# A change to a kernel

A Trainium2 kernel in Tile. Each change is traced through the code before it is run; then its result is given, and at the end why.

## The inputs

From the reference program:

~~~python
D_MODEL = 1024
BATCH = 1
SEQ = 512
DEPTH = 2
MIX_WIDTH = D_MODEL
CONV_CH = MIX_WIDTH // 2
CONV_GROUPS = 8
CONV_K = 31
DIFF_WIDTH = MIX_WIDTH - CONV_CH
HEAD_DIM = 64
N_DIFF_HEADS = DIFF_WIDTH // (2 * HEAD_DIM)
D_FF = 2816
NUM_BUCKETS = 32
MAX_DISTANCE = 128
BLOCK_Q = 128
EPS = 1e-6
IN_COLS = 2 * CONV_CH + 3 * DIFF_WIDTH
kernel_name = "hybrid_conformer_conv_diffattn_macaron"
_drawn_inputs = setup_inputs
def setup_inputs(seed: int = 0) -> dict:
    key = jax.random.key(seed)
    ks = jax.random.split(key, 24)
    f32 = jnp.float32
    def nrm(k, shape, scale):
        return jax.random.normal(k, shape, f32) * scale
    def gain(k, shape):
        return 1.0 + 0.02 * jax.random.normal(k, shape, f32)
    L = DEPTH
    return {
        "x": jax.random.normal(ks[0], (BATCH, SEQ, D_MODEL), f32),
        "rel_bias": nrm(ks[1], (NUM_BUCKETS, N_DIFF_HEADS), 0.5),
        "ffn1_norm": gain(ks[2], (L, D_MODEL)),
        "ffn1_w_gate": nrm(ks[3], (L, D_MODEL, D_FF), D_MODEL ** -0.5),
        "ffn1_w_up": nrm(ks[4], (L, D_MODEL, D_FF), D_MODEL ** -0.5),
        "ffn1_w_down": nrm(ks[5], (L, D_FF, D_MODEL), D_FF ** -0.5),
        "mix_norm": gain(ks[6], (L, D_MODEL)),
        "w_in": nrm(ks[7], (L, D_MODEL, IN_COLS), D_MODEL ** -0.5),
        "conv_w": nrm(ks[8], (L, CONV_K, CONV_CH), CONV_K ** -0.5),
        "conv_b": nrm(ks[9], (L, CONV_CH), 0.02),
        "conv_norm": gain(ks[10], (L, CONV_CH)),
        "q_norm": gain(ks[11], (L, HEAD_DIM)),
        "k_norm": gain(ks[12], (L, HEAD_DIM)),
        "lambda_q1": nrm(ks[13], (L, HEAD_DIM), 0.1),
        "lambda_k1": nrm(ks[14], (L, HEAD_DIM), 0.1),
        "lambda_q2": nrm(ks[15], (L, HEAD_DIM), 0.1),
        "lambda_k2": nrm(ks[16], (L, HEAD_DIM), 0.1),
        "subln_norm": gain(ks[17], (L, 2 * HEAD_DIM)),
        "w_out": nrm(ks[18], (L, MIX_WIDTH, D_MODEL), MIX_WIDTH ** -0.5),
        "ffn2_norm": gain(ks[19], (L, D_MODEL)),
        "ffn2_w_gate": nrm(ks[20], (L, D_MODEL, D_FF), D_MODEL ** -0.5),
        "ffn2_w_up": nrm(ks[21], (L, D_MODEL, D_FF), D_MODEL ** -0.5),
        "ffn2_w_down": nrm(ks[22], (L, D_FF, D_MODEL), D_FF ** -0.5),
    }
def setup_inputs(seed=0):
    import zlib
    import numpy as np
    out = dict(_drawn_inputs(seed))
    spreads = {}
    factors = {'ffn1_norm': 4.381,
     'conv_norm': 16.654,
     'q_norm': 5.292,
     'k_norm': 6.567,
     'lambda_q1': 2.735,
     'subln_norm': 15.885,
     'ffn2_norm': 6.408}
    for name, (base, spread) in spreads.items():
        noise = np.random.default_rng([zlib.crc32(name.encode()), seed]).standard_normal(out[name].shape)
        drawn = base * np.exp(spread * noise) if base else spread * noise
        out[name] = __import__('jax').numpy.asarray(drawn.astype(out[name].dtype))
    for name, factor in factors.items():
        out[name] = (out[name] * factor).astype(out[name].dtype)
    return out
~~~

## The kernel

This version passes the check below. Parts that the changes do not touch are left out, as marked.

~~~python
import math
from contextlib import ExitStack
import numpy as np
import concourse.bass as bass
import concourse.tile as tile
from concourse import mybir
from concourse._compat import with_exitstack
from concourse.masks import make_identity
F32 = mybir.dt.float32
F32R = mybir.dt.float32r
I32 = mybir.dt.int32
AF = mybir.ActivationFunctionType
ALU = mybir.AluOpType
AX = mybir.AxisListType
P = 128
DEPTH = 2
SEQ = 512
DM = 1024
KT = DM // P
NT = SEQ // P
DFF = 2816
FT = DFF // P
HALF = FT // 2
CC = 512
CT = CC // P
TAPS = 31
PAD = TAPS - 1
HEADS = 4
HD = 64
VD = 2 * HD
NBUCKET = 32
MAXDIST = 128
EPS = 1e-6
MASK = -1e30
RLEN = 640
STATS_AT = 5
HS = SEQ // 2
PARTS = ((0, 6), (6, 8), (14, 8))
PLAIN = PARTS[0][1]
SPACE = 392
POOL_TAPS = (TAPS, 0, 0, 10)
_COLS = [
    ("ffn1_norm", KT), ("mix_norm", KT), ("ffn2_norm", KT), ("conv_w", CT * TAPS),
    ("conv_b", CT), ("conv_norm", CT), ("q_norm", 1), ("k_norm", 1), ("subln_norm", 1),
]
_AT, NPAR = {}, 0
for _n, _w in _COLS:
    _AT[_n] = NPAR
    NPAR += _w
def lambda_init(layer):
    return 0.8 - 0.6 * math.exp(-0.3 * layer)
@with_exitstack
def trunk(ctx: ExitStack, tc: tile.TileContext, xt, par, lamv, relb, onehot,
          gu1, dn1, wag, wqkv, wout, gu2, dn2, out):
    nc = tc.nc
    V, S, G, T = nc.vector, nc.scalar, nc.gpsimd, nc.tensor
    const = ctx.enter_context(tc.tile_pool(name="const", bufs=1))
    small = ctx.enter_context(tc.tile_pool(name="small", bufs=2))
    act = ctx.enter_context(tc.tile_pool(name="act", bufs=1))
    wp = ctx.enter_context(tc.tile_pool(name="wp", bufs=1))
    tmp = ctx.enter_context(tc.tile_pool(name="tmp", bufs=2))
    psum = ctx.enter_context(tc.tile_pool(name="psum", bufs=1, space=bass.MemoryType.PSUM))
    dram = ctx.enter_context(tc.tile_pool(name="dram", bufs=1, space=bass.MemoryType.DRAM))
    def f32(ap):
        return ap.bitcast(F32)
    BANKS = {"mm": 2, "sc": 2, "po": 2, "tp": 1, "y": 1}
    def bank(tag, name):
        return psum.tile([P, 512], F32, tag=tag, name=name, bufs=BANKS[tag])
    RING = {"wraw": 5, "whi": 4, "wlo": 4, "wraw2": 2, "whi2": 2, "wlo2": 2}
    def ring(tag, n=1024):
        dt = F32 if "raw" in tag else F32R
        return wp.tile([P, n], dt, tag=tag, name=tag, bufs=RING[tag])
    def parts_of(raw, hi, lo, eng=None):
        S.activation(hi, raw, AF.Copy)
        (eng or V).tensor_tensor(out=lo, in0=raw, in1=f32(hi), op=ALU.subtract)
    def chunk(src, eng=None):
        raw, hi, lo = ring("wraw"), ring("whi"), ring("wlo")
        nc.sync.dma_start(raw, src)
        parts_of(raw, hi, lo, eng)
        return hi, lo
    def gather(src, blocks, eng=None):
        raw, hi, lo = ring("wraw"), ring("whi"), ring("wlo")
        n = 0
        while n < len(blocks):
            (half, b), w = blocks[n], 1
            while (b + w) % 8 and n + w < len(blocks) and blocks[n + w] == (half, b + w):
                w += 1
            c = b % 8
            nc.sync.dma_start(raw[:, n * P : (n + w) * P], src[half, b // 8][:, c * P : (c + w) * P])
            n += w
        c = slice(0, len(blocks) * P)
        parts_of(raw[:, c], hi[:, c], lo[:, c], eng)
        return hi, lo
    def sums(g, u):
        h = slice(0, 512), slice(512, 1024)
        w = {}
        def give(name, t, n, raw):
            w[name] = tuple(p[:, h[n]] for p in t)
            parts_of(raw, *w[name])
        whole = ring("wraw")
        nc.sync.dma_start(whole, g)
        two = ring("wraw")
        nc.sync.dma_start(two[:, h[0]], g[:, h[0]])
        nc.sync.dma_start(two[:, h[1]], u[:, h[1]])
        u2 = ring("wraw2", 512)
        nc.sync.dma_start(u2, u[:, h[1]])
        nc.gpsimd.dma_start(
            two.rearrange("p (b c) -> p b c", b=2), u[:, h[0]].unsqueeze(1).broadcast_to([P, 2, 512]), accum_op=ALU.add
        )
        more = ring("wraw")
        G.tensor_tensor(more[:, h[0]], two[:, h[1]], whole[:, h[0]], op=ALU.add)
        G.tensor_tensor(more[:, h[1]], more[:, h[0]], whole[:, h[1]], op=ALU.add)
        t = ring("whi"), ring("wlo")
        parts_of(whole, *t)
        for n, name in enumerate(("g1", "g2")):
            w[name] = tuple(p[:, h[n]] for p in t)
        t = ring("whi"), ring("wlo")
        give("u2u1", t, 0, two[:, h[1]])
        give("g1u2u1", t, 1, more[:, h[0]])
        give("u2", (ring("whi2", 512), ring("wlo2", 512)), 0, u2)
        t = ring("whi"), ring("wlo")
        give("all", t, 0, more[:, h[1]])
        give("g1u1", t, 1, two[:, h[0]])
        return w
    def mm3(ps, w, x, start, stop, pin=False):
        (wh, wl), (xh, xl) = w, x
        first = T.matmul(ps, wh, xh, start=start, stop=False)
        if pin:
            tc.keep_in_program_order(first)
        T.matmul(ps, wh, xl, start=False, stop=False)
        T.matmul(ps, wl, xh, start=False, stop=stop)
    x = act.tile([P, KT, SEQ], F32, tag="x", name="x")
    acth = act.tile([P, KT, SEQ], F32R, tag="acth", name="acth")
    actl = act.tile([P, KT, SEQ], F32R, tag="actl", name="actl")
    pars = []
    for l in range(DEPTH):
        pt = const.tile([P, NPAR], F32, tag=f"par{l}", name=f"par{l}")
        pars.append(pt)
    for l in range(DEPTH):
        nc.scalar.dma_start(pars[l], par[l])
    lead = [[ring("wraw"), ring("whi"), ring("wlo")] for _ in range(4)]
    for half in range(2):
        h, kk = slice(half * 512, (half + 1) * 512), range(half * KT // 2, (half + 1) * KT // 2)
        nc.sync.dma_start(x[:, kk[0], :], xt[kk[0]])
        for n, (raw, hi, lo) in enumerate(lead):
            nc.sync.dma_start(raw[:, h], gu1[0, n // 2, n % 2][:, h])
            parts_of(raw[:, h], hi[:, h], lo[:, h])
        for k in kk[1:]:
            nc.sync.dma_start(x[:, k, :], xt[k])
    lead = [[tuple(t[1:]) for t in lead[2 * m : 2 * m + 2]] for m in range(2)]
    ident = const.tile([P, P], F32, tag="ident", name="ident")
    make_identity(nc, ident)
    ones = const.tile([P, P], F32, tag="ones", name="ones")
    G.memset(ones, 1.0)
    ones_r = const.tile([P, P + SPACE], F32R, tag="ones_r", name="ones_r")[:, :P]
    V.tensor_scalar(ones_r, ones, 1.0, None, op0=ALU.mult)
    mhalf = const.tile([P, 16], F32, tag="mhalf", name="mhalf")
    G.memset(mhalf, -0.5)
    def col(l, name, i=0):
        c = _AT[name] + i
        return pars[l][:, c : c + 1]
    def rsqrt(v, n, use=""):
        y = small.tile([P, n], F32, tag=f"rs_y{n}{use}", name="rs_y")
        G.tensor_tensor(y, v, mhalf[:, :n], op=ALU.pow)
        return y
    def rows_rstd(s, dim, use="", pin=False):
        ps = bank("y", "ps_rows")
        for j in range(NT):
            mm = T.transpose(ps[:, j * P : (j + 1) * P], s[:, j * P : (j + 1) * P], ident)
            if pin:
                tc.keep_in_program_order(mm)
        v = small.tile([P, NT], F32, tag=f"rowv{use}", name="rowv")
        V.tensor_reduce(v, ps.rearrange("p (j c) -> p j c", j=NT), axis=AX.X, op=ALU.add)
        V.tensor_scalar(v, v, 1.0 / dim, EPS, op0=ALU.mult, op1=ALU.add)
        return rsqrt(v, NT, use), v
    def spread(rc, tag, pin=False, split=False):
        parts, dt, left = [rc], F32, ones
        if split:
            hi = small.tile([P, NT], F32R, tag="rc_hi", name="rc_hi")
            V.tensor_scalar(hi, rc, 1.0, None, op0=ALU.mult)
            lo = small.tile([P, NT], F32, tag="rc_lo", name="rc_lo")
            V.tensor_tensor(lo, rc, f32(hi), op=ALU.subtract)
            parts, dt, left = [f32(hi), lo], F32R, ones_r
        ps = bank("y", "ps_spread")
        for n, part in enumerate(parts):
            dg = tmp.tile([P, NT, P], dt, tag=("diag", "sq")[n], name="diag", bufs=1 + n)
            V.tensor_tensor(
                dg, ident.unsqueeze(1).broadcast_to([P, NT, P]),
                part.unsqueeze(2).broadcast_to([P, NT, P]), op=ALU.mult,
            )
            mm = T.matmul(ps, left, dg.rearrange("p j c -> p (j c)"), start=n == 0, stop=n == len(parts) - 1)
            if pin:
                tc.keep_in_program_order(mm)
        r = act.tile([P, SEQ], F32, tag=tag, name=tag)
        S.activation(r, ps, AF.Copy)
        return r
    class Prep:
        def __init__(self, l, gain):
            self.l, self.gain = l, gain
            self.hi, self.lo = acth, actl
            self.s = tmp.tile([P, SEQ], F32, tag="ssum", name="ssum", bufs=1)
        def tile(self, k):
            g = col(self.l, self.gain, k)
            S.activation(self.hi[:, k, :], x[:, k, :], AF.Copy, scale=g)
            V.scalar_tensor_tensor(
                self.lo[:, k, :], x[:, k, :], g, f32(self.hi[:, k, :]), op0=ALU.mult, op1=ALU.subtract
            )
            if k == 0:
                S.activation(self.s, x[:, k, :], AF.Square)
            else:
                sq = tmp.tile([P, SEQ], F32, tag="sq", name="sq")
                S.activation(sq, x[:, k, :], AF.Square)
                G.tensor_tensor(self.s, self.s, sq, op=ALU.add)
        def __getitem__(self, k):
            return self.hi[:, k, :], self.lo[:, k, :]
    def wpart(w, b, n=P):
        return w[0][:, b * n : (b + 1) * n], w[1][:, b * n : (b + 1) * n]
    def products(pr, w, ps, i, pin=False):
        for k in range(KT):
            mm3(ps, wpart(w[i], k), pr[k], k == 0, k == KT - 1, pin=pin and k == 0)
    def lead_products(pr, w, ps):
        for k in range(KT):
            for n in range(2):
                for i in range(2):
                    mm3(ps[n][i], wpart(w[n][i], k), pr[k], k == 0, k == KT - 1)
        rc, v = rows_rstd(pr.s, DM)
        return rc, v, spread(rc, "rb", split=True)
    def first_products(pr, w, ps, early=False):
        if not early:
            rc, v = rows_rstd(pr.s, DM)
            r = spread(rc, "rb", split=True)
        for k in range(KT):
            if early and k == STATS_AT:
                rc, v = rows_rstd(pr.s, DM, pin=True)
            for i in range(2):
                mm3(ps[0][i], wpart(w[0][i], k), pr[k], k == 0, k == KT - 1, pin=early and k in (0, STATS_AT))
        for i in range(2):
            for k in range(KT):
                if early and i == 0 and k == STATS_AT:
                    r = spread(rc, "rb", pin=True)
                mm3(ps[1][i], wpart(w[1][i], k), pr[k], k == 0, k == KT - 1, pin=early and k in (0, STATS_AT))
        return rc, v, r
    def pair_banks(turn):
        tag = ("sc", "po", "mm")[turn % 3]
        return [bank(tag, "ps_pair") for _ in range(2)]
    class Halves:
        def __init__(self, fp, pr, r):
            self.th = fp.tile([P, 3, KT // 2, HS], F32R, tag="th", name="th")
            self.tl = fp.tile([P, 3, KT // 2, HS], F32R, tag="tl", name="tl")
            self.whole = []
            free = [(fp, tag, 1) for tag in ("hh6", "hh7", "hl6", "hl7")]
            free += [(wp, tag, 2) for tag in ("whi2", "wlo2") for _ in range(2)]
            a, b = slice(0, HS), slice(HS, SEQ)
            for j in range(KT // 2):
                for k in (j, j + KT // 2):
                    pool, tag, bufs = free.pop()
                    h = pool.tile([P, SEQ], F32, tag=tag, name="hn", bufs=bufs)
                    V.scalar_tensor_tensor(h, x[:, k, :], col(pr.l, pr.gain, k), r, op0=ALU.mult, op1=ALU.mult)
                    self.whole.append((k, h))
                (_, ha), (_, hb) = self.whole[-2:]
                t = fp.tile([P, 3, HS], F32, tag="ht", name="ht", bufs=2)
                V.tensor_tensor(t[:, 1], hb[:, b], ha[:, b], op=ALU.subtract)
                V.tensor_tensor(ha[:, b], ha[:, a], ha[:, b], op=ALU.subtract)
                V.scalar_tensor_tensor(t[:, 0], ha[:, b], -1.0, hb[:, b], op0=ALU.mult, op1=ALU.subtract)
                V.scalar_tensor_tensor(t[:, 2], t[:, 0], -1.0, hb[:, a], op0=ALU.mult, op1=ALU.subtract)
                S.activation(self.th[:, :, j, :], t, AF.Copy)
                V.tensor_tensor(self.tl[:, :, j, :], t, f32(self.th[:, :, j, :]), op=ALU.subtract)
        def settle(self):
            for k, h in self.whole:
                S.activation(acth[:, k, :], h, AF.Copy)
                V.tensor_tensor(actl[:, k, :], h, f32(acth[:, k, :]), op=ALU.subtract)
        def get(self, name):
            if name[0] == "t" and name != "t1":
                n = int(name[1]) - 2
                return lambda j: (self.th[:, n, j, :], self.tl[:, n, j, :])
            k0, c = {"b11": (0, 0), "t1": (0, HS), "b21": (KT // 2, 0), "b22": (KT // 2, HS)}[name]
            return lambda j: (acth[:, k0 + j, c : c + HS], actl[:, k0 + j, c : c + HS])
    def seven(halves, w, banks, fp, before, last):
        a, d = banks[0][:, :HS], banks[0][:, HS:]
        b, c = banks[1][:, :HS], banks[1][:, HS:]
        two = banks[1].rearrange("p (n c) -> p n c", n=2)
        keep = fp.tile([P, 4, HS], F32, tag="gn", name="keep", bufs=2)
        g = keep[:, 0::2]
        def go(ps, wt, xt, first=False):
            at = halves.get(xt)
            for j in range(KT // 2):
                (wh, wl), (xh, xl) = wpart(w[wt], j), at(j)
                for i, (l, r) in enumerate(((wh, xh), (wh, xl), (wl, xh))):
                    mm = T.matmul(ps, l, r, start=first and i == j == 0, stop=False, skip_group_check=True)
                    if i == j == 0:
                        tc.keep_in_program_order(mm)
        go(c, "u2u1", "t1", first=True)
        S.activation(keep[:, 3], c, AF.Copy)
        go(d, "u2", "t4", first=True)
        before()
        go(a, "g1", "b11")
        S.activation(keep[:, :2], banks[0].rearrange("p (n c) -> p n c", n=2), AF.Copy)
        go(b, "g2", "b21")
        if not last:
            go(c, "all", "b22")
        go(a, "g1u2u1", "t2")
        S.activation(keep[:, 2], a, AF.Copy)
        if last:
            go(c, "all", "b22")
        V.tensor_tensor(two, two, g, op=ALU.add)
        S.activation(g, two, AF.Silu)
        def rest():
            go(a, "g1u1", "t3")
            V.tensor_tensor(d, a, keep[:, 3], op=ALU.add)
            V.tensor_tensor(a, a, keep[:, 1], op=ALU.add)
            us = banks[0].rearrange("p (n c) -> p n c", n=2)
            V.scalar_tensor_tensor(us, us, -1.0, g, op0=ALU.mult, op1=ALU.mult)
            return banks[0]
        return rest
    def ffn(pr, gu, dn, after, lead=None, aside=None):
        with tc.tile_pool(name="ffn", bufs=1) as fp:
            r = halves = None
            for m0, many in PARTS:
                hh, held, late = [], [], []
                def gated(n, us):
                    hi = fp.tile([P, SEQ], F32R, tag=f"hh{n}", name="hh")
                    lo = fp.tile([P, SEQ], F32R, tag=f"hl{n}", name="hl")
                    S.activation(hi, us, AF.Copy)
                    V.tensor_tensor(lo, us, f32(hi), op=ALU.subtract)
                    hh.append((hi, lo))
                def finish():
                    if late:
                        n, rest = late.pop()
                        gated(n, rest())
                for mm in range(many):
                    m = m0 + mm
                    if m == 4 and aside:
                        aside()
                    if m >= PLAIN:
                        w = sums(gu[m, 0], gu[m, 1])
                        late.append((mm, seven(halves, w, pair_banks(m), fp, finish, mm == many - 1)))
                        continue
                    w = lead[m] if lead and m < 2 else [chunk(gu[m, 0]), chunk(gu[m, 1])]
                    held.append((mm, w, pair_banks(m)))
                    if m == 0:
                        continue
                    if m == 1:
                        first = lead_products if lead else first_products
                        _, _, r = first(pr, [h[1] for h in held], [h[2] for h in held])
                    else:
                        for i in range(2):
                            products(pr, w, held[-1][2][i], i)
                    for n, _, ps in held:
                        gs = fp.tile([P, 2, SEQ], F32, tag="gn", name="gs", bufs=2)
                        us = gs[:, 1]
                        V.tensor_tensor(gs[:, 0], ps[0], r, op=ALU.mult)
                        S.activation(gs[:, 0], gs[:, 0], AF.Silu)
                        V.tensor_tensor(us, ps[1], r, op=ALU.mult)
                        V.tensor_tensor(us, us, gs[:, 0], op=ALU.mult)
                        gated(n, us)
                    held = []
                    if m == 1:
                        halves = Halves(fp, pr, r)
                finish()
                if m0 == 0:
                    halves.settle()
                blocks = [divmod(m0 + kk, HALF) for kk in range(many)]
                blocks = [(half, m * HALF + f) for m in range(KT) for half, f in blocks]
                w = None
                for m in range(KT):
                    ps = bank(("sc", "po", "mm")[(m0 + many + m) % 3], "ps_d")
                    for kk in range(many):
                        b = m * many + kk
                        if b % 8 == 0:
                            w = gather(dn, blocks[b : b + 8])
                        mm3(ps, wpart(w, b % 8), hh[kk], kk == 0, kk == many - 1)
                    V.scalar_tensor_tensor(x[:, m, :], ps, 0.5, x[:, m, :], op0=ALU.mult, op1=ALU.add)
                    if m0 + many == FT:
                        after(m)
    bias = const.tile([P, HEADS, SEQ], F32, tag="bias", name="bias")
    def make_bias():
        ext = small.tile([NBUCKET + 1, HEADS], F32, tag="relb", name="relb", bufs=1)
        V.memset(ext, MASK)
        nc.gpsimd.dma_start(ext[:NBUCKET, :], relb)
        d1 = dram.tile([HEADS, RLEN], F32, tag="d1", name="d1")
        for a, n in ((0, 512), (512, RLEN - 512)):
            oh = tmp.tile([P, SEQ], F32, tag="sq", name="oneh")[: NBUCKET + 1, :n]
            nc.gpsimd.dma_start(oh, onehot[:, a : a + n])
            row = tmp.tile([P, SEQ], F32, tag="sq", name="brow")[:HEADS, :n]
            ps = bank("tp", "ps_bias")
            T.matmul(ps[:HEADS, :n], ext, oh, start=True, stop=True)
            V.tensor_scalar(row, ps[:HEADS, :n], -1.0, None, op0=ALU.mult)
            nc.gpsimd.dma_start(d1[:, a : a + n], row)
        d2 = dram.tile([HEADS, P, RLEN], F32, tag="d2", name="d2")
        nc.gpsimd.dma_start(d2, d1.unsqueeze(1).broadcast_to([HEADS, P, RLEN]))
        skew = bass.AP(d2.tensor, d2.offset + P - 1, [[RLEN - 1, P], [P * RLEN, HEADS], [1, SEQ]])
        nc.gpsimd.dma_start(bias, skew)
    nlam, gq, gsub, ghalf = [], [], [], []
    def make_scalars():
        for l in range(DEPTH):
            lv = tmp.tile([P, SEQ], F32, tag="sq", name="lamv")[:, : 4 * HD].rearrange("p (n d) -> p n d", n=4)
            nc.gpsimd.dma_start(lv, lamv[l].partition_broadcast(P))
            pr = tmp.tile([P, SEQ], F32, tag="sq", name="lamp")[:, : 2 * HD].rearrange("p (n d) -> p n d", n=2)
            V.tensor_tensor(pr[:, 0, :], lv[:, 0, :], lv[:, 1, :], op=ALU.mult)
            V.tensor_tensor(pr[:, 1, :], lv[:, 2, :], lv[:, 3, :], op=ALU.mult)
            d = small.tile([P, 2], F32, tag="lamd", name="lamd", bufs=1)
            V.tensor_reduce(d, pr, axis=AX.X, op=ALU.add)
            e = small.tile([P, 2], F32, tag="lame", name="lame", bufs=1)
            S.activation(e, d, AF.Exp)
            nl = const.tile([P, 1], F32, tag=f"nlam{l}", name=f"nlam{l}")
            V.scalar_tensor_tensor(nl, e[:, 1:2], -lambda_init(l), e[:, 0:1], op0=ALU.add, op1=ALU.subtract)
            nlam.append(nl)
            g = const.tile([P, 2], F32, tag=f"gq{l}", name=f"gq{l}")
            V.memset(g, 0.0)
            for m in range(2):
                d = slice(m * HD, (m + 1) * HD)
                V.scalar_tensor_tensor(
                    g[d, m : m + 1], col(l, "q_norm")[d], -math.sqrt(HD), col(l, "k_norm")[d],
                    op0=ALU.mult, op1=ALU.mult,
                )
            gq.append(g)
            g = const.tile([P, 1], F32, tag=f"gsub{l}", name=f"gsub{l}")
            V.tensor_scalar(g, col(l, "subln_norm"), math.sqrt(VD) * (1.0 - lambda_init(l)), None, op0=ALU.mult)
            gsub.append(g)
            g = const.tile([P, CT], F32, tag=f"ghalf{l}", name=f"ghalf{l}")
            c = _AT["conv_norm"]
            V.tensor_scalar(g, pars[l][:, c : c + CT], 0.5, None, op0=ALU.mult)
            ghalf.append(g)
            c = _AT["conv_w"]
            V.tensor_scalar(pars[l][:, c : c + CT * TAPS], pars[l][:, c : c + CT * TAPS], 0.5, None, op0=ALU.mult)
    def mixer(l, pr, after):
        with tc.tile_pool(name="mix", bufs=1) as mp, tc.tile_pool(name="mt", bufs=2) as mt:
            us = [None] * CT
            row = {}
            turn = iter(range(12))
            held = []
            def conv_in(c):
                w = [chunk(wag[l, c, i], V if c < 3 else G) for i in range(2)]
                held.append((c, w, pair_banks(next(turn))))
                if c == 0:
                    return
                if c == 1:
                    row["c"], v, row["b"] = first_products(
                        pr, [h[1] for h in held], [h[2] for h in held], early=True
                    )
                    row["eps"] = small.tile([P, NT], F32, tag="rowe", name="rowe")
                    V.tensor_scalar(row["eps"], v, HD * EPS, None, op0=ALU.mult)
                    S.activation(small.tile([P, NT], F32, tag="rowx", name="rowx"), row["eps"], AF.Exp)
                else:
                    for i in range(2):
                        products(pr, w, held[-1][2][i], i)
                for n, _, ps in held:
                    gl = mt.tile([P, SEQ], F32, tag="gl", name="gl", bufs=1)
                    V.tensor_tensor(gl, ps[1], row["b"], op=ALU.mult)
                    S.activation(gl, gl, AF.Tanh, scale=0.5)
                    al = ps[0]
                    V.scalar_tensor_tensor(al, gl, 1.0, al, op0=ALU.add, op1=ALU.mult)
                    u = mp.tile([P, PAD + SEQ], F32, tag="u", name="u", bufs=4)
                    G.memset(u[:, :PAD], 0.0)
                    V.tensor_tensor(u[:, PAD:], al, row["b"], op=ALU.mult)
                    us[n] = u
                held.clear()
            qz = mp.tile([P, 2, HEADS, SEQ], F32, tag="qz", name="qz")
            kt = mp.tile([P, HEADS, SEQ], F32, tag="kt", name="kt")
            vv = mp.tile([P, NT, HEADS, VD], F32, tag="vv", name="vv")
            wts, qns = {}, {}
            def project(which, pair):
                if pair == 0:
                    wts[which] = [chunk(wqkv[l, which, kc], G) for kc in range(KT // 2)]
                w = wts[which]
                js = (2 * pair, 2 * pair + 1)
                ps = pair_banks(next(turn))
                for k in range(KT):
                    wh, wl = wpart(w[k // 2], k % 2, 512)
                    xh, xl = pr[k]
                    for n, j in enumerate(js):
                        t = slice(j * P, (j + 1) * P)
                        T.matmul(ps[n], xh[:, t], wh, start=k == 0, stop=False)
                        T.matmul(ps[n], xh[:, t], wl, start=False, stop=False)
                        T.matmul(ps[n], xl[:, t], wh, start=False, stop=k == KT - 1)
                ep = row["eps"][:, js[0] : js[1] + 1].unsqueeze(2).broadcast_to([P, 2, 8])
                ss = bank("tp", "ps_ss")[:, :16].rearrange("p (j g) -> p j g", j=2)
                for n, j in enumerate(js):
                    sq = tmp.tile([P, SEQ], F32, tag="sq", name="sq")
                    S.activation(sq, ps[n], AF.Square)
                    V.tensor_reduce(ss[:, n, :], sq.rearrange("p (g d) -> p g d", d=HD), axis=AX.X, op=ALU.add)
                v = small.tile([P, 2, 8], F32, tag="qkv", name="qkv", bufs=2)
                V.tensor_tensor(v, ss, ep, op=ALU.add)
                rq = rsqrt(v.rearrange("p j g -> p (j g)"), 16).rearrange("p (j g) -> p j g", j=2)
                for n, j in enumerate(js):
                    qn = mt.tile([P, SEQ], F32, tag="e0", name="qn", bufs=4)
                    V.tensor_tensor(
                        qn.rearrange("p (g d) -> p g d", d=HD), ps[n].rearrange("p (g d) -> p g d", d=HD),
                        rq[:, n, :].unsqueeze(2).broadcast_to([P, 8, HD]), op=ALU.mult,
                    )
                    qns[which, j] = qn, ps[n]
            def project_values(j):
                if 2 not in wts:
                    wts[2] = [chunk(wqkv[l, 2, kc], G) for kc in range(KT // 2)]
                t = slice(j * P, (j + 1) * P)
                ps = bank("mm", "ps_v")
                for k in range(KT):
                    wh, wl = wpart(wts[2][k // 2], k % 2, 512)
                    xh, xl = pr[k]
                    T.matmul(ps, xh[:, t], wh, start=k == 0, stop=False)
                    T.matmul(ps, xh[:, t], wl, start=False, stop=False)
                    T.matmul(ps, xl[:, t], wh, start=False, stop=k == KT - 1)
                S.activation(vv[:, j].rearrange("p h d -> p (h d)"), ps, AF.Copy, scale=row["c"][:, j : j + 1])
            def to_features(which, pair):
                for j in (2 * pair, 2 * pair + 1):
                    qn, pt = qns[which, j]
                    for h in range(HEADS):
                        T.transpose(pt[:, h * P : (h + 1) * P], qn[:, h * P : (h + 1) * P], ident)
                    pt = pt.rearrange("p (h t) -> p h t", h=HEADS)
                    t = slice(j * P, (j + 1) * P)
                    if which == 1:
                        S.activation(kt[:, :, t], pt, AF.Copy)
                    else:
                        for m in range(2):
                            S.activation(qz[:, m, :, t], pt, AF.Copy, scale=gq[l][:, m : m + 1])
            ch, cl = acth, actl
            ys = [None] * CT
            csum = mp.tile([P, SEQ], F32, tag="csum", name="csum")
            def conv_square(c, y):
                if c == 0:
                    S.activation(csum, y, AF.Square)
                else:
                    sq = mt.tile([P, SEQ], F32, tag="csq", name="csq", bufs=1)
                    S.activation(sq, y, AF.Square)
                    G.tensor_tensor(csum, csum, sq, op=ALU.add)
            def conv_taps(c, n):
                wc = _AT["conv_w"] + c * TAPS
                yp = None
                if n:
                    yp = mp.tile([P, SEQ], F32, tag="yp%d" % (n < TAPS), name="yp")
                    G.tensor_scalar(yp, us[c][:, 0:SEQ], pars[l][:, wc : wc + 1], col(l, "conv_b", c),
                                    op0=ALU.mult, op1=ALU.add)
                    for t in range(1, n):
                        p = mt.tile([P, SEQ], F32, tag="prod", name="prod")
# ... lines 535 to 554 left out
            def conv_finish():
                rcv = spread(rows_rstd(csum, CC, "c")[0], "rb")
                for c in range(CT):
                    z = ys[c]
                    hg = ghalf[l][:, c : c + 1]
                    G.tensor_tensor(z, z, rcv, op=ALU.mult)
                    th = mt.tile([P, SEQ], F32, tag="gl", name="th", bufs=1)
                    S.activation(th, z, AF.Tanh, scale=hg)
                    V.scalar_tensor_tensor(z, th, 1.0, z, op0=ALU.add, op1=ALU.mult)
                    S.activation(ch[:, c, :], z, AF.Copy, scale=hg)
                    V.scalar_tensor_tensor(cl[:, c, :], z, hg, f32(ch[:, c, :]), op0=ALU.mult, op1=ALU.subtract)
            steps = [(i, h) for i in reversed(range(NT)) for h in range(HEADS)]
            sums, pos, maps, ats = {}, {}, {}, {}
            def softmaxes(i, h):
                W = (i + 1) * P
                tq = slice(i * P, W)
                if h == 0:
                    sums[i] = small.tile([P, 2, HEADS], F32, tag="sums", name="sums")
                scs = [bank(tag, "ps_sc")[:, :W] for tag in ("sc", "po")]
                e0 = mt.tile([P, SEQ], F32, tag="e0", name="e", bufs=4)[:, :W]
# ... lines 575 to 577 left out
                for m, (sc, e) in enumerate(zip(scs, (e0, scs[1]))):
                    mn = small.tile([P, 1], F32, tag=f"mn{m}", name="mn")
# ... lines 580 to 584 left out
                r2 = small.tile([P, 1], F32, tag="r2", name="r2")
                V.reciprocal(r2, sm[:, 1, h : h + 1])
                c2 = small.tile([P, 1], F32, tag="c2", name="c2")
# ... lines 588 to 590 left out
            def keys_first(i, h):
                pt = bank("tp", "ps_at")
                for j in range(i + 1):
                    t = slice(j * P, (j + 1) * P)
                    T.transpose(pt[:, t], maps[i, h][:, t], ident)
                at = mt.tile([P, SEQ], F32, tag="at", name="at")
                S.activation(at[:, : (i + 1) * P], pt[:, : (i + 1) * P], AF.Copy)
                ats[i, h] = at
            def values(i, h):
# ... lines 600 to 607 left out
                se = small.tile([P, HEADS], F32, tag="se", name="se")
                V.scalar_tensor_tensor(se, sums[i][:, 0, :], VD * EPS, sums[i][:, 0, :], op0=ALU.mult, op1=ALU.mult)
                sq = tmp.tile([P, SEQ], F32, tag="sq", name="sq")
                S.activation(sq, po, AF.Square)
                so = small.tile([P, HEADS], F32, tag="so", name="so")
# ... lines 613 to 615 left out
                ov = mt.tile([P, HEADS, VD], F32, tag="ov", name="ov")
# ... lines 617 to 622 left out
            def block_out(i):
                tq = slice(i * P, (i + 1) * P)
                po = pos[i]
                for h in range(HEADS):
                    T.transpose(po[:, h * P : (h + 1) * P], outs[i][:, h, :], ident)
                pt = po.rearrange("p (h t) -> p h t", h=HEADS)
                S.activation(ch[:, CT:, tq], pt, AF.Copy, scale=gsub[l])
                V.scalar_tensor_tensor(
                    cl[:, CT:, tq], pt, gsub[l], f32(ch[:, CT:, tq]), op0=ALU.mult, op1=ALU.subtract
                )
            def attend(n):
                if n < len(steps):
                    softmaxes(*steps[n])
                if 2 <= n < len(steps) + 2:
                    keys_first(*steps[n - 2])
                if 3 <= n < len(steps) + 3:
                    values(*steps[n - 3])
                if n >= 5 and steps[n - 5][1] == HEADS - 1:
                    block_out(steps[n - 5][0])
# ... lines 642 to 677 left out
    for k in range(KT):
        pr.tile(k)
    def aside():
        make_scalars()
        make_bias()
    for l in range(DEPTH):
        nxt = {}
        def then(l2, gain):
            def after(m):
                if m == 0:
                    nxt["p"] = Prep(l2, gain)
                nxt["p"].tile(m)
            return after
        def last(m):
            nc.sync.dma_start(out[m], x[:, m, :])
# ... lines 693 to 710 left out
def _layout(inp):
    a = {k: np.asarray(v) for k, v in inp.items()}
    L = DEPTH
# ... lines 714 to 743 left out
_ORDER = ["xt", "par", "lamv", "relb", "onehot", "gu1", "dn1", "wag", "wqkv", "wout", "gu2", "dn2"]
def kernel(**inputs):
# ... lines 746 to 749 left out
    args = [
        nc.dram_tensor(f"in_{n}", arrays[n].shape, mybir.dt.from_np(arrays[n].dtype), kind="ExternalInput").ap()
        for n in _ORDER
    ]
    args.append(nc.dram_tensor("out_0", (KT, P, SEQ), F32, kind="ExternalOutput").ap())
# ... lines 755 to 760 left out
~~~

## The check

Each version is built for the chip and then run in the instruction-level simulator with its race detector on. The run must end, and the outputs must be finite and agree with the reference within bounds. A version can fail by a data race, a semaphore race, a deadlock, NaN or inf, wrong values, a read of memory that it has not written, or a refusal by the build. The simulator fills memory that was never written with NaN and refuses most reads of bytes that still belong to an earlier tile. Tile gives a tile its slot at its first write; tiles of one tag take their slots in the order in which the code first writes them, while other ready work may be reordered; a deadlock over slots is found when the kernel is built.

## Change 1, to the kernel above

~~~diff
--- before.py
+++ after.py
@@ -35,9 +35,12 @@
 RLEN = 640
 STATS_AT = 5
 HS = SEQ // 2
-PARTS = ((0, 6), (6, 8), (14, 8))
-PLAIN = PARTS[0][1]
-SPACE = 392
+PARTS = (
+    ((0, 1, 2, 3, 4, 5), "first"),
+    ((6, 11, 7, 12, 8, 13), "seven"),
+    ((14, 17, 15, 18, 16, 19), "seven"),
+    ((9, 10, 20, 21), "plain"),
+)
 POOL_TAPS = (TAPS, 0, 0, 10)
 _COLS = [
     ("ffn1_norm", KT), ("mix_norm", KT), ("ffn2_norm", KT), ("conv_w", CT * TAPS),
@@ -150,10 +153,9 @@
     lead = [[tuple(t[1:]) for t in lead[2 * m : 2 * m + 2]] for m in range(2)]
     ident = const.tile([P, P], F32, tag="ident", name="ident")
     make_identity(nc, ident)
-    ones = const.tile([P, P], F32, tag="ones", name="ones")
-    G.memset(ones, 1.0)
-    ones_r = const.tile([P, P + SPACE], F32R, tag="ones_r", name="ones_r")[:, :P]
-    V.tensor_scalar(ones_r, ones, 1.0, None, op0=ALU.mult)
+    ones_r = const.tile([P, P + 8], F32R, tag="ones_r", name="ones_r")[:, :P]
+    V.tensor_scalar(ones_r, ident, 0.0, 1.0, op0=ALU.mult, op1=ALU.add)
+    ones = f32(ones_r)
     mhalf = const.tile([P, 16], F32, tag="mhalf", name="mhalf")
     G.memset(mhalf, -0.5)
     def col(l, name, i=0):
@@ -248,13 +250,12 @@
             self.th = fp.tile([P, 3, KT // 2, HS], F32R, tag="th", name="th")
             self.tl = fp.tile([P, 3, KT // 2, HS], F32R, tag="tl", name="tl")
             self.whole = []
-            free = [(fp, tag, 1) for tag in ("hh6", "hh7", "hl6", "hl7")]
-            free += [(wp, tag, 2) for tag in ("whi2", "wlo2") for _ in range(2)]
+            four = [fp.tile([P, 4, SEQ], F32, tag=tag, name="hn") for tag in ("yh", "yl")]
+            free = [t[:, n] for t in four for n in range(4)]
             a, b = slice(0, HS), slice(HS, SEQ)
             for j in range(KT // 2):
                 for k in (j, j + KT // 2):
-                    pool, tag, bufs = free.pop()
-                    h = pool.tile([P, SEQ], F32, tag=tag, name="hn", bufs=bufs)
+                    h = free.pop()
                     V.scalar_tensor_tensor(h, x[:, k, :], col(pr.l, pr.gain, k), r, op0=ALU.mult, op1=ALU.mult)
                     self.whole.append((k, h))
                 (_, ha), (_, hb) = self.whole[-2:]
@@ -304,18 +305,128 @@
             go(c, "all", "b22")
         V.tensor_tensor(two, two, g, op=ALU.add)
         S.activation(g, two, AF.Silu)
-        def rest():
+        def rest(out=None):
             go(a, "g1u1", "t3")
             V.tensor_tensor(d, a, keep[:, 3], op=ALU.add)
             V.tensor_tensor(a, a, keep[:, 1], op=ALU.add)
             us = banks[0].rearrange("p (n c) -> p n c", n=2)
-            V.scalar_tensor_tensor(us, us, -1.0, g, op0=ALU.mult, op1=ALU.mult)
-            return banks[0]
+            to = us if out is None else out.rearrange("p (n c) -> p n c", n=2)
+            V.scalar_tensor_tensor(to, us, -1.0, g, op0=ALU.mult, op1=ALU.mult)
+            return banks[0] if out is None else out
         return rest
+    class Hidden:
+        def __init__(self, fp, n):
+            self.fp, self.n, self.parts = fp, n, [None] * (2 * n)
+            self.th = fp.tile([P, 3, n, HS], F32R, tag="yh", name="yh")
+            self.tl = fp.tile([P, 3, n, HS], F32R, tag="yl", name="yl")
+        def add(self, mm, rest):
+            j, second = divmod(mm, 2)
+            a, b = slice(0, HS), slice(HS, SEQ)
+            h = tmp.tile([P, SEQ], F32, tag="sq", name="hid")
+            rest(h)
+            if not second:
+                V.tensor_tensor(h[:, b], h[:, a], h[:, b], op=ALU.subtract)
+                self.held = h
+            k = second * self.n + j
+            hi = self.fp.tile([P, SEQ], F32R, tag=f"hh{mm}", name="hh")
+            lo = self.fp.tile([P, SEQ], F32R, tag=f"hl{mm}", name="hl")
+            S.activation(hi, h, AF.Copy)
+            V.tensor_tensor(lo, h, f32(hi), op=ALU.subtract)
+            self.parts[k] = hi, lo
+            if second:
+                ha, hb = self.held, h
+                t = self.fp.tile([P, 3, HS], F32, tag="ht", name="ht", bufs=2)
+                V.scalar_tensor_tensor(t[:, 0], ha[:, b], -1.0, hb[:, b], op0=ALU.mult, op1=ALU.subtract)
+                V.scalar_tensor_tensor(t[:, 1], t[:, 0], -1.0, ha[:, a], op0=ALU.mult, op1=ALU.subtract)
+                V.scalar_tensor_tensor(t[:, 2], t[:, 0], -1.0, hb[:, a], op0=ALU.mult, op1=ALU.subtract)
+                S.activation(self.th[:, :, j, :], t, AF.Copy)
+                V.tensor_tensor(self.tl[:, :, j, :], t, f32(self.th[:, :, j, :]), op=ALU.subtract)
+        def get(self, name):
+            if name[0] == "t" and name != "t1":
+                n = int(name[1]) - 2
+                return lambda j: (self.th[:, n, j, :], self.tl[:, n, j, :])
+            k0, c = {"b11": (0, 0), "t1": (0, HS), "b21": (self.n, 0), "b22": (self.n, HS)}[name]
+            return lambda j: tuple(t[:, c : c + HS] for t in self.parts[k0 + j])
+    def load_blocks(dst, src, m, fs):
+        n = 0
+        while n < len(fs):
+            half, f = divmod(fs[n], HALF)
+            b, w = m * HALF + f, 1
+            while n + w < len(fs) and fs[n + w] == fs[n] + w and f + w < HALF and (b + w) % 8:
+                w += 1
+            c = b % 8
+            nc.sync.dma_start(dst[:, n * P : (n + w) * P], src[half, b // 8][:, c * P : (c + w) * P])
+            n += w
+    def down_sums(dn, m, m2, f1, f2):
+        c = len(f1) * P
+        h = slice(0, c), slice(c, 2 * c)
+        whole, two, u1, more = ring("wraw"), ring("wraw"), ring("wraw2", 512), ring("wraw")
+        load_blocks(two[:, h[0]], dn, m2, f2)
+        load_blocks(u1[:, h[0]], dn, m2, f1)
+        load_blocks(whole[:, h[0]], dn, m, f1)
+        load_blocks(whole[:, h[1]], dn, m, f2)
+        G.tensor_tensor(two[:, h[1]], two[:, h[0]], u1[:, h[0]], op=ALU.add)
+        G.tensor_tensor(more[:, h[0]], two[:, h[1]], whole[:, h[0]], op=ALU.add)
+        G.tensor_tensor(more[:, h[1]], more[:, h[0]], whole[:, h[1]], op=ALU.add)
+        G.tensor_tensor(u1[:, h[0]], u1[:, h[0]], whole[:, h[0]], op=ALU.add)
+        w = {}
+        for raw, names in ((two, ("u2", "u2u1")), (whole, ("g1", "g2")), (more, ("g1u2u1", "all")), (u1, ("g1u1",))):
+            two_ = len(names) > 1
+            hi, lo = (ring("whi"), ring("wlo")) if two_ else (ring("whi2", 512), ring("wlo2", 512))
+            e = slice(0, c * len(names))
+            parts_of(raw[:, e], hi[:, e], lo[:, e])
+            for n, name in enumerate(names):
+                w[name] = hi[:, h[n]], lo[:, h[n]]
+        return w
+    def seven_down(hid, w, banks, fp, m, m2, first):
+        a, d = banks[0][:, :HS], banks[0][:, HS:]
+        b, c = banks[1][:, :HS], banks[1][:, HS:]
+        n = hid.n
+        keep = fp.tile([P, 4, HS], F32, tag="gn", name="keep", bufs=2)
+        begun = set()
+        def go(ps, wt, xt, js=range(n)):
+            at = hid.get(xt)
+            bank_of = 0 if ps is a or ps is d else 1
+            for i, j in enumerate(js):
+                (wh, wl), (xh, xl) = wpart(w[wt], j), at(j)
+                for l, (s, r) in enumerate(((wh, xh), (wh, xl), (wl, xh))):
+                    mm = T.matmul(ps, s, r, start=bank_of not in begun, stop=False, skip_group_check=True)
+                    begun.add(bank_of)
+                    if i == l == 0:
+                        tc.keep_in_program_order(mm)
+        def save(i, ps):
+            S.activation(keep[:, i], ps, AF.Copy, scale=0.5)
+        most, rest = (range(n - 1), range(n - 1, n)) if first else (range(n), ())
+        go(c, "u2u1", "t1")
+        save(3, c)
+        go(a, "g1", "b11")
+        save(0, a)
+        go(b, "g2", "b21", most)
+        go(d, "u2", "t4", most)
+        go(c, "all", "b22", most)
+        go(a, "g1u2u1", "t2", most)
+        if rest:
+            go(b, "g2", "b21", rest)
+            go(c, "all", "b22", rest)
+            go(d, "u2", "t4", rest)
+            go(a, "g1u2u1", "t2", rest)
+        save(1, d)
+        save(2, a)
+        halves_of = lambda t: t.rearrange("p (n c) -> p n c", n=2)
+        xm, xn = x[:, m, :], x[:, m2, :]
+        V.scalar_tensor_tensor(xm, banks[1], 0.5, xm, op0=ALU.mult, op1=ALU.add)
+        V.tensor_tensor(halves_of(xm), halves_of(xm), keep[:, 0::2], op=ALU.add)
+        V.tensor_tensor(halves_of(xn), halves_of(xn), keep[:, 1::2], op=ALU.subtract)
+        go(a, "g1u1", "t3")
+        V.scalar_tensor_tensor(halves_of(xn), a.unsqueeze(1).broadcast_to([P, 2, HS]), -0.5, halves_of(xn),
+                               op0=ALU.mult, op1=ALU.add)
     def ffn(pr, gu, dn, after, lead=None, aside=None):
         with tc.tile_pool(name="ffn", bufs=1) as fp:
             r = halves = None
-            for m0, many in PARTS:
+            turn = iter(range(100))
+            for fs, kind in PARTS:
+                many = len(fs)
+                hid = Hidden(fp, many // 2) if kind == "seven" else None
                 hh, held, late = [], [], []
                 def gated(n, us):
                     hi = fp.tile([P, SEQ], F32R, tag=f"hh{n}", name="hh")
@@ -326,17 +437,19 @@
                 def finish():
                     if late:
                         n, rest = late.pop()
-                        gated(n, rest())
-                for mm in range(many):
-                    m = m0 + mm
+                        if hid:
+                            hid.add(n, rest)
+                        else:
+                            gated(n, rest())
+                for mm, m in enumerate(fs):
+                    if kind != "first":
+                        w = sums(gu[m, 0], gu[m, 1])
+                        late.append((mm, seven(halves, w, pair_banks(next(turn)), fp, finish, mm == many - 1)))
+                        continue
                     if m == 4 and aside:
                         aside()
-                    if m >= PLAIN:
-                        w = sums(gu[m, 0], gu[m, 1])
-                        late.append((mm, seven(halves, w, pair_banks(m), fp, finish, mm == many - 1)))
-                        continue
                     w = lead[m] if lead and m < 2 else [chunk(gu[m, 0]), chunk(gu[m, 1])]
-                    held.append((mm, w, pair_banks(m)))
+                    held.append((mm, w, pair_banks(next(turn))))
                     if m == 0:
                         continue
                     if m == 1:
@@ -357,22 +470,30 @@
                     if m == 1:
                         halves = Halves(fp, pr, r)
                 finish()
-                if m0 == 0:
+                if kind == "first":
                     halves.settle()
-                blocks = [divmod(m0 + kk, HALF) for kk in range(many)]
+                if hid:
+                    f1, f2 = sorted(fs[0::2]), sorted(fs[1::2])
+                    for m in range(KT // 2):
+                        w = down_sums(dn, m, m + KT // 2, f1, f2)
+                        seven_down(hid, w, pair_banks(next(turn)), fp, m, m + KT // 2, m == 0)
+                    continue
+                blocks = [divmod(f, HALF) for f in fs]
                 blocks = [(half, m * HALF + f) for m in range(KT) for half, f in blocks]
-                w = None
+                w = banks = None
                 for m in range(KT):
-                    ps = bank(("sc", "po", "mm")[(m0 + many + m) % 3], "ps_d")
+                    if m % 2 == 0:
+                        banks = pair_banks(next(turn))
+                    ps = banks[m % 2]
                     for kk in range(many):
                         b = m * many + kk
                         if b % 8 == 0:
                             w = gather(dn, blocks[b : b + 8])
                         mm3(ps, wpart(w, b % 8), hh[kk], kk == 0, kk == many - 1)
                     V.scalar_tensor_tensor(x[:, m, :], ps, 0.5, x[:, m, :], op0=ALU.mult, op1=ALU.add)
-                    if m0 + many == FT:
+                    if kind == "plain":
                         after(m)
-    bias = const.tile([P, HEADS, SEQ], F32, tag="bias", name="bias")
+    table = []
     def make_bias():
         ext = small.tile([NBUCKET + 1, HEADS], F32, tag="relb", name="relb", bufs=1)
         V.memset(ext, MASK)
@@ -389,7 +510,7 @@
         d2 = dram.tile([HEADS, P, RLEN], F32, tag="d2", name="d2")
         nc.gpsimd.dma_start(d2, d1.unsqueeze(1).broadcast_to([HEADS, P, RLEN]))
         skew = bass.AP(d2.tensor, d2.offset + P - 1, [[RLEN - 1, P], [P * RLEN, HEADS], [1, SEQ]])
-        nc.gpsimd.dma_start(bias, skew)
+        table.append(skew)
     nlam, gq, gsub, ghalf = [], [], [], []
     def make_scalars():
         for l in range(DEPTH):
@@ -425,6 +546,8 @@
             V.tensor_scalar(pars[l][:, c : c + CT * TAPS], pars[l][:, c : c + CT * TAPS], 0.5, None, op0=ALU.mult)
     def mixer(l, pr, after):
         with tc.tile_pool(name="mix", bufs=1) as mp, tc.tile_pool(name="mt", bufs=2) as mt:
+            bias = mp.tile([P, HEADS, SEQ], F32, tag="bias", name="bias")
+            nc.gpsimd.dma_start(bias, table[0])
             us = [None] * CT
             row = {}
             turn = iter(range(12))
~~~

### Trace

1. Hunks in order.
- `PARTS` becomes four lists with a kind each; `PLAIN` and `SPACE` go.
- `ones` becomes a bitcast of `ones_r`, which is built from `ident` and shrinks to P+8 columns.
- `Halves` takes its eight tiles from two [P,4,SEQ] tiles, tags `yh` and `yl`.
- `rest` gains `out`.
- `Hidden`, `load_blocks`, `down_sums` and `seven_down` are new: rings `wraw`, `wraw2`, `whi`, `wlo`, `whi2`, `wlo2`, tags `hh*`, `hl*`, `ht`, `gn`, and PSUM pairs.
- `ffn` walks the lists and takes banks from `turn`.
- `bias` moves from `const` to `mp` and is loaded in each mixer from the saved `skew`.

2. Coverage: 0–5; 6,7,8,11,12,13; 14–19; 9,10,20,21. That is 22 blocks, each once. For 6,11,7,12,8,13, `f1`=[6,7,8] and `f2`=[11,12,13], so pair j is (6+j, 11+j), as `divmod(mm, 2)` pairs them. The third list gives 14–16 with 17–19. No index is lost.

3. Ones: `V.tensor_scalar(ones_r, ident, 0.0, 1.0, mult, add)` gives 1.0 everywhere, since `make_identity` fills `ident` before it. Plain `spread` takes `ones` with an F32 `dg`; the bitcast keeps F32 with F32. Fine.

4. Space in the ffn phase, bytes per partition. Gone: `hh6,hh7,hl6,hl7` 4×2048 = 8192; `ones` 512; `ones_r` 2080→544, 1536; `bias` 8192. Sum 18432. Added: `yh` and `yl` at max(4·512·4 = 8192, 3·3·256·4 = 9216) = 9216 each, 18432. Net zero, and 544 is a multiple of 32. In the mixer phase `const` loses 10240 and `mp` gains 8192. It fits.

5. Does `Hidden` overwrite `Halves` tiles still in use? `th` of `Hidden` is first written at `add` with mm=1, in the second part. The last reads of `whole` are in `halves.settle()`, traced when kind is "first", so earlier. `Halves` keeps its own `th`/`tl` tags for the later gate products. The third part's `yh` is first written after all four `seven_down` calls of the second part are traced. No cycle is formed.

6. Algebra of the hidden side. Name B11,B12 = halves of ha; B21,B22 = halves of hb; T1=B12−B11. The first tile sets `h[:, b]` = B11−B12 = −T1. Then t[0] = T1−B22 = −T2. t[1] = −t[0]−B11 = B22−B12 = T3. t[2] = T2−B21 = T4. `get` maps t2→0, t3→1, t4→2. All match `Halves`, which forms T3 differently but equally. `ha[:, a]` is unaltered B11 when t[1] reads it, and `hi`/`lo` are taken after the change, so `t1` reads −T1.

7. Weight side, question of sign. In `sums` the same names serve a result whose second row comes out negated (`-1.0` in `rest`). Here `dn` is the array that `gather` uses with +0.5 for every m, so m2 blocks enter positive. With A21' = −u1 and A22' = −u2: `u2u1` = −S1, `g1u2u1` = A11−S1 = −S2, `all` = A12−S2 = S4, `g1u1` = A11−A21' = S3. The second output row is then negated, and must be subtracted from x.

8. `seven_down` products. c = P5, saved as keep[3] = 0.5·P5. a = P1, saved as keep[0]. b = P2. d = u2·T4 = −P4, saved as keep[1]. c gains S4·B22 = P3. a gains P6 and is saved as keep[2]. xm gains 0.5·[P2, P5+P3] + 0.5·[P1, P1+P6], which is C11, C12. xn loses 0.5·[−P4, P5]; a then gains P7 and xn loses 0.5·(P1+P6+P7) in both halves. So xn loses the negated row, as step 7 requires. Values agree.

9. Does the start flag spoil a half-bank? `start=bank_of not in begun` fires on c's first matmul in bank 1 and a's first in bank 0. The PSUM page of the Trainium skill states that `first_mm` clears the bits of the whole 2 KiB bank, and that a later matmul without it overwrites where a bit is clear. b and d therefore begin by overwriting. The first matmul of each `go` is held by `keep_in_program_order`, so b cannot precede c's start, nor d a's. `ps is a` compares the same Python objects. With first=True, `most` is range(2) and the rest range(2,3): j=2 is added for b, c, d and a before `save(1, d)` and `save(2, a)`. On other calls `rest` is (), skipped.

10. Reads of a half while its neighbour is written: `save(0, a)` precedes `go(d…)` in the same bank. Tile's bank tracking serializes two engines on one bank. xm's read is bank 1 alone, and each V instruction has at most one PSUM input, which the PSUM page of the Trainium skill permits.

11. `down_sums` data: c=384. `two[:, h1]` = u2+u1 is formed before `u1` is altered by adding g1. `whole` holds f1 then f2 of m. Widths read, 768 and 384, are all written. `load_blocks` for 6,7,8 at m=0: b=6, w grows to 2, (6+2)%8=0 stops it; then block 8 at chunk 1, column 0. For m=3, f=6, b=39: w=1 makes 40%8=0, stop, then 40,41 together. For 11–13 half=1, f=0. At most chunk 87//8=10. Bounds hold.

12. Slots, a possible deadlock. One `down_sums` call needs 3 of 5 `wraw`, 1 of 2 `wraw2`, 3 of 4 `whi`, 1 of 2 `whi2`. All of one call live together; the next call's second `whi` needs one of the first call's to be released, by matmuls needing only the first call's tiles. `gn`: at most two `keep`s live in `seven`, one after `finish()`. `sq`: a pair occupies both slots, and a third `hid` waits only on reads traced earlier; `aside` runs in the first part and `Prep` in the last, so neither falls between. Bank tags rotate 3; only the current and previous pairs are live. Uses are 6+4, 6+4, 6+4, 4+4 = 38 < 100. No waiting ring appears.

13. Plain part: `gated` appends to `hh` in mm order, matching blocks (0,9),(0,10),(1,9),(1,10). Its 32 blocks split evenly by 8. `after(m)` now runs here, when x[m] holds every part, and all gate products reading `acth` precede `Prep`'s writes by tracked dependencies.

14. Bias: `table[0]` is appended by `aside` at m==4 of the first list, before a mixer opens. `d2` is written once, in `make_bias`, and the `dram` pool stays open, so both layers read the written table. `skew` is the same access as before, reached through `d2.tensor`. The lines of `softmaxes` that read `bias` are left out; the local name is bound before that nested function.

15. Weighing: no fault found. The riskiest new access is the half-bank accumulation in `seven_down`, closed by `begun` together with `keep_in_program_order`; next is the reuse of `yh`, closed by `settle()`. The forecast is that the version passes, with residual doubt over the space total and unseen lines.

Verdict before the run: it passes the check (chance of passing: 87 in 100).

### Result

The version passed the check. It also gave the right result on a Trainium2 chip.

## Why change 1 passed

A near version deadlocked:

~~~text
DeadlockException: Deadlock detected!
Tile wraw2_1450 (needed by I-1451, InstDMACopy from kernel.py::109) is waiting for a slot of tag 'wraw2' (without tag= or offset=, a tile's tag is its name) of pool 'wp' (bufs=2); all of that tag's slots are held by wraw2_1181, wraw2_1318.
Tile whi2_1197 (needed by I-1199, InstActivation from kernel.py::77) is waiting for a slot of tag 'whi2' (without tag= or offset=, a tile's tag is its name) of pool 'wp' (bufs=2); all of that tag's slots are held by whi2_1065, whi2_954.
Tile hn_326 (needed by I-329, InstTensorScalarPtr from kernel.py::258) is waiting for a slot of tag 'yl' of pool 'ffn' (bufs=1); all of that tag's slots are held by hn_327.
[cut]
~~~

From that version to this one:

~~~diff
--- before.py
+++ after.py
@@ -154,5 +154,5 @@
     ident = const.tile([P, P], F32, tag="ident", name="ident")
     make_identity(nc, ident)
-    ones_r = const.tile([P, P], F32R, tag="ones_r", name="ones_r")
+    ones_r = const.tile([P, P + 8], F32R, tag="ones_r", name="ones_r")[:, :P]
     V.tensor_scalar(ones_r, ident, 0.0, 1.0, op0=ALU.mult, op1=ALU.add)
     ones = f32(ones_r)
@@ -251,5 +251,6 @@
             self.tl = fp.tile([P, 3, KT // 2, HS], F32R, tag="tl", name="tl")
             self.whole = []
-            free = [fp.tile([P, 4, SEQ], F32, tag=tag, name="hn")[:, n] for tag in ("yh", "yl") for n in range(4)]
+            four = [fp.tile([P, 4, SEQ], F32, tag=tag, name="hn") for tag in ("yh", "yl")]
+            free = [t[:, n] for t in four for n in range(4)]
             a, b = slice(0, HS), slice(HS, SEQ)
             for j in range(KT // 2):
@@ -338,5 +339,5 @@
                 V.scalar_tensor_tensor(t[:, 0], ha[:, b], -1.0, hb[:, b], op0=ALU.mult, op1=ALU.subtract)
                 V.scalar_tensor_tensor(t[:, 1], t[:, 0], -1.0, ha[:, a], op0=ALU.mult, op1=ALU.subtract)
-                V.scalar_tensor_tensor(t[:, 2], t[:, 0], -1.0, hb[:, a], op0=ALU.mult, op1=ALU.add)
+                V.scalar_tensor_tensor(t[:, 2], t[:, 0], -1.0, hb[:, a], op0=ALU.mult, op1=ALU.subtract)
                 S.activation(self.th[:, :, j, :], t, AF.Copy)
                 V.tensor_tensor(self.tl[:, :, j, :], t, f32(self.th[:, :, j, :]), op=ALU.subtract)
~~~

The place where it could most easily have broken is the scratch in `Halves`. `four = [fp.tile([P, 4, SEQ], F32, tag=tag, name="hn") for tag in ("yh", "yl")]` makes one tile per tag, and `free = [t[:, n] for t in four for n in range(4)]` cuts eight views from the two. With `bufs=1` each tag's one slot is then taken once in `Halves`; `Hidden` takes it again later.

The near version put `fp.tile(...)[:, n]` inside the double loop. That gave four separate full tiles for each one-slot tag. `free.pop()` starts at the end, so `ha` is the last `yl` tile and `hb` the one before it. The message shows exactly this: `hn_326` waits for `yl`, held by `hn_327`. That slot cannot be freed, because a reader of `ha`, `V.tensor_tensor(t[:, 1], hb[:, b], ha[:, b], op=ALU.subtract)`, needs `hb` first; `settle()` reads `ha` later still. The `whi2` and `wraw2` waits are likely consequences: `seven` needs `halves`.

The rule, each `tile()` call is a tile and tiles of one tag share its slots, is borne out by the message. The earlier kernel gave each of the eight tiles its own slot through four `fp` tags and two two-slot `wp` tags. The near version's other sign, `op1=ALU.add` in `t[:, 2]`, would likely give wrong values; not run, since no program was built.

The trace in hindsight. The forecast was right. Steps 6 to 9 decide the values: `t[:, 2]` must be T2−B21, as step 6 derives. Step 4 counts one slot of 9216 bytes per tag, and step 5 closes the handover from `Halves` to `Hidden`. Neither step 5 nor step 12 tests the first writes of `yh` and `yl` inside `Halves`, where the near version stopped; step 1 only notes the two tiles. Step 14 rests on left-out lines: the call that passes `aside` to `ffn`. The pass settles the doubt over space and the unseen lines for this version, and the chip run agrees on the result.

To carry over. When several scratch buffers are merged under one tag with `bufs=1`, count the `tile()` calls, not the views. Check that no second tile of the tag must be written before the first one's last read.
